# A change to a kernel

A Trainium2 kernel in Tile. Each change is traced through the code before it is run; then its result is given, and at the end why.

## The inputs

From the reference program:

~~~python
D_MODEL = 1024
BATCH = 1
SEQ = 512
DEPTH = 1
SSD_EXPAND = 2
D_INNER = SSD_EXPAND * D_MODEL
SSD_HEAD_DIM = 64
SSD_HEADS = D_INNER // SSD_HEAD_DIM
SSD_GROUPS = 8
D_STATE = 128
SSD_CONV = 4
SSD_CHUNK = 128
SSD_CONV_DIM = D_INNER + 2 * SSD_GROUPS * D_STATE
SSD_NORM_GROUP = D_INNER // SSD_GROUPS
ATTN_WINDOWS = (128, 512, 2048)
ATTN_DILATIONS = (1, 4, 16)
ATTN_N_GROUPS = 3
ATTN_HEADS_PER_GROUP = 8
ATTN_HEAD_DIM = 64
ATTN_BLOCK = 128
ATTN_WIDTH = ATTN_N_GROUPS * ATTN_HEADS_PER_GROUP * ATTN_HEAD_DIM
ATTN_OUT = ATTN_HEADS_PER_GROUP * ATTN_HEAD_DIM
D_FF = 2816
FFN_CONV = 3
EPS = 1e-6
IN_WIDTHS = (D_INNER, SSD_CONV_DIM, SSD_HEADS, ATTN_WIDTH, ATTN_WIDTH, ATTN_WIDTH, D_MODEL, D_MODEL)
IN_SPLITS = tuple(sum(IN_WIDTHS[:i + 1]) for i in range(len(IN_WIDTHS) - 1))
D_IN_PROJ = sum(IN_WIDTHS)
kernel_name = 'hybrid_ssd_dilated_attn_block'
_drawn_inputs = setup_inputs
def setup_inputs(seed: int = 0) -> dict:
    key = jax.random.key(seed)
    ks = jax.random.split(key, 20)
    f32 = jnp.float32
    def dense(k, shape, fan_in):
        return jax.random.normal(k, shape, f32) * fan_in ** -0.5
    def gain(k, shape):
        return 1.0 + 0.05 * jax.random.normal(k, shape, f32)
    x = jax.random.normal(ks[0], (BATCH, SEQ, D_MODEL), f32)
    norm1_g = gain(ks[1], (DEPTH, D_MODEL))
    w_in = dense(ks[2], (DEPTH, D_MODEL, D_IN_PROJ), D_MODEL)
    ssd_conv_w = dense(ks[3], (DEPTH, SSD_CONV, SSD_CONV_DIM), SSD_CONV)
    ssd_conv_b = 0.02 * jax.random.normal(ks[4], (DEPTH, SSD_CONV_DIM), f32)
    dt0 = jnp.exp(jax.random.uniform(ks[5], (DEPTH, SSD_HEADS), f32, math.log(1e-3), math.log(1e-1)))
    dt_bias = dt0 + jnp.log(-jnp.expm1(-dt0))
    a_log = jnp.log(jax.random.uniform(ks[6], (DEPTH, SSD_HEADS), f32, 1.0, 16.0))
    d_skip = 1.0 + 0.1 * jax.random.normal(ks[7], (DEPTH, SSD_HEADS), f32)
    ssd_norm_g = gain(ks[8], (DEPTH, D_INNER))
    w_ssd_proj = dense(ks[9], (DEPTH, D_INNER, D_MODEL), D_INNER)
    q_norm_g = gain(ks[10], (DEPTH, ATTN_HEAD_DIM))
    k_norm_g = gain(ks[11], (DEPTH, ATTN_HEAD_DIM))
    w_attn_proj = dense(ks[12], (DEPTH, ATTN_OUT, D_MODEL), ATTN_OUT)
    w_out = dense(ks[13], (DEPTH, D_MODEL, D_MODEL), D_MODEL)
    norm2_g = gain(ks[14], (DEPTH, D_MODEL))
    w_up = dense(ks[15], (DEPTH, D_MODEL, 2 * D_FF), D_MODEL)
    ffn_conv_w = dense(ks[16], (DEPTH, FFN_CONV, 2 * D_FF), FFN_CONV)
    ffn_conv_b = 0.02 * jax.random.normal(ks[17], (DEPTH, 2 * D_FF), f32)
    w_down = dense(ks[18], (DEPTH, D_FF, D_MODEL), D_FF)
    return {'x': x, 'norm1_g': norm1_g, 'w_in': w_in, 'ssd_conv_w': ssd_conv_w, 'ssd_conv_b': ssd_conv_b,
            'dt_bias': dt_bias, 'a_log': a_log, 'd_skip': d_skip, 'ssd_norm_g': ssd_norm_g,
            'w_ssd_proj': w_ssd_proj, 'q_norm_g': q_norm_g, 'k_norm_g': k_norm_g,
            'w_attn_proj': w_attn_proj, 'w_out': w_out, 'norm2_g': norm2_g, 'w_up': w_up,
            'ffn_conv_w': ffn_conv_w, 'ffn_conv_b': ffn_conv_b, 'w_down': w_down}
def setup_inputs(seed=0):
    import zlib
    import numpy as np
    out = dict(_drawn_inputs(seed))
    spreads = {}
    factors = {'ssd_conv_b': 3.782, 'q_norm_g': 8.0, 'k_norm_g': 8.0, 'ffn_conv_b': 4.343}
    for name, (base, spread) in spreads.items():
        noise = np.random.default_rng([zlib.crc32(name.encode()), seed]).standard_normal(out[name].shape)
        drawn = base * np.exp(spread * noise) if base else spread * noise
        out[name] = __import__('jax').numpy.asarray(drawn.astype(out[name].dtype))
    for name, factor in factors.items():
        out[name] = (out[name] * factor).astype(out[name].dtype)
    return out
~~~

## The kernel

This version passes the check below.

~~~python
from contextlib import ExitStack
import concourse.bass as bass
import concourse.tile as tile
from concourse import mybir
from concourse.masks import make_identity
from concourse._compat import with_exitstack
F32 = mybir.dt.float32
F32R = mybir.dt.float32r
AF = mybir.ActivationFunctionType
ALU = mybir.AluOpType
AX = mybir.AxisListType
PSUM = bass.MemoryType.PSUM
DRAM = bass.MemoryType.DRAM
P = 128
S = 512
NT = S // P
D = 1024
KD = D // P
EPS = 1e-6
NEG = -1.0e30
LAG = 2
ORDERED = lambda E: {E.PE, E.Activation, E.DVE}
Z0, XS0, B0, C0, DT0 = 0, 2048, 4096, 5120, 6144
Q0, K0, V0, GS0, GA0 = 6176, 7712, 9248, 10784, 11808
DFF = 2816
NF = DFF // P
@with_exitstack
def kernel_body(
    ctx: ExitStack,
    tc: tile.TileContext,
    x, norm1_g, w_in, ssd_conv_w, ssd_conv_b, dt_bias, a_log, d_skip, ssd_norm_g,
    w_ssd_proj, q_norm_g, k_norm_g, w_attn_proj, w_out, norm2_g, w_up,
    ffn_conv_w, ffn_conv_b, w_down, out,
):
    nc = tc.nc
    x, out = x[0], out[0]
    w_in, w_ssd_proj, w_attn_proj, w_out, w_up, w_down = (
        w[0] for w in (w_in, w_ssd_proj, w_attn_proj, w_out, w_up, w_down))
    def stt(o, a, s, b, op0, op1):
        nc.vector.scalar_tensor_tensor(o, a, s, b, op0=op0, op1=op1)
    def pool(name, side="left", bufs=1):
        return tc.tile_pool(name=name, bufs=bufs, side=side, reuse_waits="tile")
    cp = ctx.enter_context(pool("const"))
    wp = ctx.enter_context(pool("weights"))
    pp = ctx.enter_context(tc.tile_pool(name="psum", bufs=1, space=PSUM))
    dp = ctx.enter_context(tc.tile_pool(name="dram", bufs=1, space=DRAM))
    def bank(tag, name):
        return pp.tile([P, 512], F32, tag=tag, name=name, bufs={"mm": 4, "tr": 2, "aux": 2}[tag])
    def chan_piece(w, c0, n, k0=0, nk=KD):
        return w[k0 * P:(k0 + nk) * P, c0:c0 + n].rearrange("(k p) c -> p k c", p=P)
    pieces = []
    for g in range(3):
        for c0 in (V0, Q0, K0):
            pieces += [chan_piece(w_in, c0 + g * 512, 512, k, 2) for k in range(0, KD, 2)]
    for g in range(8):
        pieces += [chan_piece(w_in, c, P) for c in (
            B0 + g * P, C0 + g * P, XS0 + g * 256, XS0 + g * 256 + P, Z0 + g * 256, Z0 + g * 256 + P)]
    pieces += [chan_piece(w_in, c0 + m * P, P) for c0 in (GS0, GA0) for m in range(KD)]
    pieces += [chan_piece(w_attn_proj, m * 256, 256, 0, 4) for m in range(4)]
    pieces += [chan_piece(w_ssd_proj, m * 512, 512, k, 2) for m in range(2) for k in range(0, 16, 2)]
    pieces += [chan_piece(w_out, n * 512, 512, k, 2) for n in range(2) for k in range(0, KD, 2)]
    pieces += [chan_piece(w_up, i * DFF + m * P, P) for m in range(NF) for i in range(2)]
    pieces += [chan_piece(w_down, n * 512, 512, k, 2) for n in range(2) for k in range(0, NF, 2)]
    made = []
    used = [0]
    def make_piece():
        n = len(made)
        if n == len(pieces):
            return
        src = pieces[n]
        shape = [P, src.shape[1], src.shape[2]]
        raw = wp.tile(shape, F32, tag="raw", name=f"raw{n}", bufs=3)
        nc.sync.dma_start(raw, src)
        hi = wp.tile(shape, F32R, tag="whi", name=f"whi{n}", bufs=3)
        lo = wp.tile(shape, F32R, tag="wlo", name=f"wlo{n}", bufs=3)
        nc.scalar.copy(hi, raw)
        nc.vector.tensor_sub(lo, raw, hi.bitcast(F32))
        made.append((hi, lo))
    def next_piece(ahead=1):
        i = used[0]
        used[0] += 1
        while len(made) < min(i + 1 + ahead, len(pieces)):
            make_piece()
        return made[i]
    sides = []
    def tick():
        for s in list(sides):
            if s[1] > 0:
                s[1] -= 1
                continue
            try:
                s[1] = (next(s[0]) or 1) - 1
            except StopIteration:
                sides.remove(s)
    def start(gen, wait=0):
        sides.append([gen, wait])
    def finish():
        while sides:
            tick()
    def mm_chan(ps, w, xh, xl, c=0, n=P, nk=KD, t0=0, nt=S, ticks=True):
        hi, lo = w
        i, total = 0, 3 * nk
        for a, b in ((hi, xh), (hi, xl), (lo, xh)):
            for k in range(nk):
                nc.tensor.matmul(ps[:, t0:t0 + nt], a[:, k, c:c + n], b[:, k, t0:t0 + nt],
                                 start=(i == 0), stop=(i == total - 1))
                i += 1
                if ticks and i == 12 and total > 12:
                    tick()
    ET = mybir.EngineType
    ctx.enter_context(tc.manual_schedule(engines=ORDERED(ET)))
    ident = cp.tile([P, P], F32, tag="ident", name="ident")
    make_identity(nc, ident)
    ones = cp.tile([P, P], F32, tag="ones", name="ones")
    nc.vector.memset(ones, 1.0)
    nhalf = cp.tile([P, 1], F32, tag="nhalf", name="nhalf")
    nc.vector.memset(nhalf, -0.5)
    epsb = cp.tile([P, 1], F32, tag="epsb", name="epsb")
    nc.vector.memset(epsb, EPS)
    triu = cp.tile([P, P], F32, tag="triu", name="triu")
    nc.gpsimd.affine_select(out=triu, in_=ones, pattern=[[1, P]], compare_op=ALU.is_ge,
                            fill=0.0, base=0, channel_multiplier=-1)
    tril = cp.tile([P, P], F32, tag="tril", name="tril")
    nc.gpsimd.affine_select(out=tril, in_=ones, pattern=[[-1, P]], compare_op=ALU.is_ge,
                            fill=0.0, base=0, channel_multiplier=1)
    sc = cp.tile([P, 368], F32, tag="sc", name="sc")
    CW, CB, GS, FB, FW = 0, 128, 168, 192, 236
    qkg = cp.tile([P, 2], F32, tag="qkg", name="qkg")
    dsk = cp.tile([P, 16], F32, tag="dsk", name="dsk")
    acs = cp.tile([P, NT, 32], F32, tag="acs", name="acs")
    dtt = cp.tile([P, NT, 32], F32, tag="dtt", name="dtt")
    dtd = cp.tile([P, NT, 32], F32, tag="dtd", name="dtd")
    cdec = cp.tile([P, NT, 32], F32, tag="cdec", name="cdec")
    wdh = cp.tile([P, KD, 32], F32R, tag="wdh", name="wdh")
    wdl = cp.tile([P, KD, 32], F32R, tag="wdl", name="wdl")
    scr_a = dp.tile([32, S], F32, tag="scr_a", name="scr_a")
    scr_e = dp.tile([32, S], F32, tag="scr_e", name="scr_e")
    stat = dp.tile([S, 3, 16], F32, tag="stat", name="stat")
    scr_v = dp.tile([8, S], F32, tag="scr_v", name="scr_v")
    scr_r = dp.tile([8, S], F32, tag="scr_r", name="scr_r")
    scr_f = dp.tile([24, S], F32, tag="scr_f", name="scr_f")
    comb_cm = pool("comb")
    comb = comb_cm.__enter__()
    hT_cm = pool("hT")
    hT = hT_cm.__enter__()
    hh = hT.tile([P, KD, S], F32R, tag="hh", name="hh")
    hl = hT.tile([P, KD, S], F32R, tag="hl", name="hl")
    ap_cm = pool("attn_out", side="right")
    ap = ap_cm.__enter__()
    ah = ap.tile([P, 4, S], F32R, tag="ah", name="ah")
    al = ap.tile([P, 4, S], F32R, tag="al", name="al")
    yp_cm = pool("ssd_y", side="right")
    yp = yp_cm.__enter__()
    ysb = yp.tile([P, 16, S], F32, tag="ysb", name="ysb")
    def wide(b):
        return ysb[:, b:b + 2, :].rearrange("p a b -> p (a b)")
    def rstd(ss, rs, n):
        nc.vector.tensor_scalar(ss, ss, 1.0 / n, EPS, op0=ALU.mult, op1=ALU.add)
        nc.gpsimd.tensor_tensor(rs, ss, nhalf.broadcast_to(tuple(ss.shape)) if ss.shape[1] > 1 else nhalf, op=ALU.pow)
    def transpose_split(hn, t, name, oh, ol):
        for half in range(2):
            ps = bank("tr", f"tr_{name}{t}_{half}")
            for k in range(4):
                kk = half * 4 + k
                nc.tensor.transpose(ps[:, k * P:(k + 1) * P], hn[:, kk * P:(kk + 1) * P], ident)
            p3 = ps.rearrange("p (k t) -> p k t", k=4)
            o = (slice(None), slice(half * 4, half * 4 + 4), slice(t * P, (t + 1) * P))
            nc.scalar.copy(oh[o], p3)
            nc.vector.tensor_sub(ol[o], p3, oh[o].bitcast(F32))
    gbr = ysb[0:1, 14:16, :].rearrange("p a b -> p (a b)")
    nc.sync.dma_start(wide(0), x[0:P, :])
    nc.sync.dma_start(gbr, norm1_g)
    nc.sync.dma_start(wide(2), x[P:2 * P, :])
    make_piece()
    for t in range(2, NT):
        nc.sync.dma_start(wide(2 * t), x[t * P:(t + 1) * P, :])
    gb1 = []
    for i in range(2):
        ps = bank("aux", f"ps_gb{i}")
        nc.tensor.matmul(ps, ones[0:1, :], gbr[:, i * 512:(i + 1) * 512], start=True, stop=True)
        gb1.append(ps)
    for t in range(NT):
        xt, hn = wide(2 * t), wide(8 + 2 * (t % 2))
        ss = cp.tile([P, 1], F32, tag="ss", name=f"ss_{t}", bufs=4)
        rs = cp.tile([P, 1], F32, tag="rs", name=f"rs_{t}", bufs=4)
        nc.scalar.activation(wide(12), xt, AF.Square, accum_out=ss)
        rstd(ss, rs, D)
        for i in range(2):
            c = slice(i * 512, (i + 1) * 512)
            stt(hn[:, c], xt[:, c], rs, gb1[i], ALU.mult, ALU.mult)
        transpose_split(hn, t, "x", hh, hl)
    def params():
        r1, r2, r3, r4 = (ysb[:n, 12, i * P:(i + 1) * P] for i, n in enumerate((128, 108, 88, 44)))
        nc.sync.dma_start(r1, ssd_conv_w[0].rearrange("k (b p) -> (k b) p", p=P))
        o = 0
        for v, n in ((ssd_conv_b, 32), (norm1_g, 8), (ssd_norm_g, 16), (norm2_g, 8), (ffn_conv_b, 44)):
            nc.sync.dma_start(r2[o:o + n, :], v[0].rearrange("(b p) -> b p", p=P))
            o += n
        nc.sync.dma_start(r3, ffn_conv_w[0, 0:2].rearrange("k (b p) -> (k b) p", p=P))
        nc.sync.dma_start(r4, ffn_conv_w[0, 2].rearrange("(b p) -> b p", p=P))
        for j, v in enumerate((q_norm_g, k_norm_g)):
            for i in range(2):
                nc.sync.dma_start(qkg[i * 64:(i + 1) * 64, j:j + 1], v[0].unsqueeze(1))
        nc.vector.tensor_scalar(qkg[:, 0:1], qkg[:, 0:1], 0.125, None, op0=ALU.mult)
        for i in range(2):
            nc.sync.dma_start(dsk[i * 64:(i + 1) * 64, :],
                              d_skip[0].rearrange("(b i) -> i b", i=2)[i].partition_broadcast(64))
        yield 3
        ps = bank("tr", "ps_sc")
        o = 0
        for r, n in ((r1, 128), (r2, 108), (r3, 88), (r4, 44)):
            nc.tensor.transpose(ps[:, o:o + n], r, ident[:n, :n])
            o += n
        nc.vector.tensor_copy(sc, ps[:, :368])
    def time_steps():
        def small(i):
            return ysb[:, 13, i * P:(i + 1) * P] if i < 4 else ysb[:, 15, (i - 4) * P:(i - 3) * P]
        wdt = ysb[:, 14, 0:256].rearrange("p (k c) -> p k c", k=KD)
        nc.sync.dma_start(wdt, chan_piece(w_in, DT0, 32))
        dtb = cp.tile([32, 1], F32, tag="dtb", name="dtb")
        nc.sync.dma_start(dtb, dt_bias[0].unsqueeze(1))
        abc = cp.tile([P, 32], F32, tag="abc", name="abc")
        nc.sync.dma_start(abc, a_log[0].partition_broadcast(P))
        yield 2
        nc.scalar.copy(wdh, wdt)
        nc.vector.tensor_sub(wdl, wdt, wdh.bitcast(F32))
        nc.scalar.activation(abc, abc, AF.Exp)
        yield 1
        ps = bank("aux", "ps_dt")
        mm_chan(ps[:32, :], (wdh, wdl), hh, hl, n=32, ticks=False)
        dtr = ysb[0:32, 12, :]
        nc.scalar.activation(dtr, ps[:32, :], AF.Identity, bias=dtb, scale=1.0)
        yield 1
        ps = bank("aux", "ps_dtT")
        for c in range(NT):
            nc.tensor.transpose(ps[:, c * 32:(c + 1) * 32], dtr[:, c * P:(c + 1) * P], ident[:32, :32])
        v, e, r, s_, s2, h = (small(i) for i in range(6))
        nc.vector.tensor_copy(v, ps[:, :P])
        stt(e, v, -1.0, v, ALU.mult, ALU.max)
        nc.scalar.activation(e, e, AF.Exp, scale=-1.0)
        yield 1
        nc.vector.tensor_scalar(r, e, 2.0, None, op0=ALU.add)
        nc.vector.reciprocal(r, r)
        nc.vector.tensor_mul(s_, e, r)
        nc.vector.tensor_mul(s2, s_, s_)
        nc.vector.tensor_scalar(h, s2, 1.0 / 17, None, op0=ALU.mult)
        yield 1
        for d in (15, 13, 11, 9, 7, 5, 3):
            stt(h, h, 1.0 / d, s2, ALU.add, ALU.mult)
        stt(h, h, 1.0, s_, ALU.add, ALU.mult)
        yield 1
        nc.vector.tensor_scalar(v, v, 0.0, None, op0=ALU.max)
        dt2 = dtt.rearrange("p c h -> p (c h)")
        stt(dt2, h, 2.0, v, ALU.mult, ALU.add)
        av = small(6)
        stt(av.rearrange("p (c h) -> p c h", c=NT), dtt, -1.0, abc.unsqueeze(1).broadcast_to((P, NT, 32)),
            ALU.mult, ALU.mult)
        yield 1
        ps = bank("aux", "ps_acs")
        nc.tensor.matmul(ps[:, 0:P], triu, av, start=True, stop=True)
        nc.tensor.matmul(ps[:, P:2 * P], ones, av, start=True, stop=True)
        acs2 = acs.rearrange("p c h -> p (c h)")
        nc.vector.tensor_copy(acs2, ps[:, 0:P])
        nc.scalar.activation(cdec.rearrange("p c h -> p (c h)"), ps[:, P:2 * P], AF.Exp)
        dd, ea = small(1), small(2)
        nc.vector.tensor_sub(dd, ps[:, P:2 * P], acs2)
        nc.vector.tensor_scalar(dd, dd, 0.0, None, op0=ALU.min)
        nc.scalar.activation(dd, dd, AF.Exp)
        nc.vector.tensor_mul(dtd.rearrange("p c h -> p (c h)"), dt2, dd)
        nc.scalar.activation(ea, acs2, AF.Exp)
        yield 2
        ps = bank("aux", "ps_acsT")
        nc.tensor.transpose(ps[:, 0:P], acs2, ident)
        nc.tensor.transpose(ps[:, P:2 * P], ea, ident)
        at = ysb[:, 14, 256:512].rearrange("p (j l) -> p j l", j=2)
        nc.vector.tensor_copy(at, ps[:, :2 * P].rearrange("p (j l) -> p j l", j=2))
        for j, scr in enumerate((scr_a, scr_e)):
            for c in range(NT):
                nc.sync.dma_start(scr[:, c * P:(c + 1) * P], at[c * 32:(c + 1) * 32, j, :])
    start(params())
    start(time_steps(), 6)
    aa_cm = pool("attn_a", side="right")
    aa = aa_cm.__enter__()
    ab_cm = pool("attn_b", side="right")
    ab = ab_cm.__enter__()
    mneg = aa.tile([P, 3, P], F32, tag="mneg", name="mneg")
    for j, src in enumerate((triu, tril)):
        nc.vector.tensor_scalar(mneg[:, j, :], src, -NEG, NEG, op0=ALU.mult, op1=ALU.add)
    res4 = aa.tile([P, 4], F32, tag="res4", name="res4")
    nc.vector.reduce_sum(res4, ident.rearrange("p (a b) -> p b a", b=4), axis=AX.X)
    nc.vector.tensor_mul(mneg[:, 2, :].rearrange("p (a b) -> p a b", b=4),
                         tril.rearrange("p (a b) -> p a b", b=4),
                         res4.unsqueeze(1).broadcast_to((P, 32, 4)))
    nc.vector.tensor_scalar(mneg[:, 2, :], mneg[:, 2, :], -NEG, NEG, op0=ALU.mult, op1=ALU.add)
    kz = aa.tile([P, 4, 2, S], F32, tag="kz", name="kz")
    nc.gpsimd.memset(kz[64:128, :, 0, :], 0.0)
    nc.gpsimd.memset(kz[0:64, :, 1, :], 0.0)
    vts = [(aa, ab)[i].tile([P, NT, 512], F32, tag=f"vt{i}", name=f"vt{i}") for i in range(2)]
    qts = [(aa, ab)[i].tile([P, 4, S], F32, tag=f"qt{i}", name=f"qt{i}") for i in range(2)]
    sts = [comb.tile([P, NT, 2, 8], F32, tag=f"st{g}", name=f"st{g}") for g in range(3)]
    def tok(g, k, b, h):
        if g == 0:
            return h[:, k, b * P:(b + 1) * P]
        return h[:, k, :].rearrange("p (i q) -> p q i", q=4)[:, b, :]
    def proj_tok(g, name, fin):
        pss = [bank("mm", f"ps_{name}{b}") for b in range(NT)]
        for kq in range(4):
            hi, lo = next_piece()
            for b in range(NT):
                for j, (w, xx) in enumerate(((hi, hh), (hi, hl), (lo, hh))):
                    for k in range(2):
                        nc.tensor.matmul(pss[b], tok(g, kq * 2 + k, b, xx), w[:, k, :],
                                         start=(kq == 0 and j == 0 and k == 0),
                                         stop=(kq == 3 and j == 2 and k == 1))
                if kq == 3:
                    fin(b, pss[b])
                if b % 2:
                    tick()
    def norm_heads(which, g, b, ps):
        nm = f"{which}_{g}_{b}"
        qr = ab.tile([P, 512], F32, tag="qr", name=f"qr{nm}", bufs=4)
        nc.scalar.copy(qr, ps)
        sq = ab.tile([P, 512], F32, tag="qsq", name=f"qsq{nm}", bufs=1)
        nc.scalar.activation(sq, qr, AF.Square)
        ss = ab.tile([P, 8], F32, tag="qss", name=f"qss{nm}", bufs=4)
        nc.vector.reduce_sum(ss, sq.rearrange("p (h d) -> p h d", h=8), axis=AX.X)
        rs = ab.tile([P, 8], F32, tag="qrs", name=f"qrs{nm}", bufs=4)
        rstd(ss, rs, 64)
        def later():
            q3 = qr.rearrange("p (h d) -> p h d", h=8)
            nc.vector.tensor_mul(q3, q3, rs.unsqueeze(2).broadcast_to((P, 8, 64)))
            yield 1
            ps = bank("tr", f"ps_tq{nm}")
            for j in range(4):
                nc.tensor.transpose(ps[:, j * P:(j + 1) * P], qr[:, j * P:(j + 1) * P], ident)
            p3 = ps.rearrange("p (j t) -> p j t", j=4)
            bs = slice(b * P, (b + 1) * P)
            if which == 0:
                nc.scalar.activation(qts[g % 2][:, :, bs], p3, AF.Copy, scale=qkg[:, 0:1])
            else:
                nc.scalar.activation(kz[0:64, :, 0, bs], p3[0:64], AF.Copy, scale=qkg[0:64, 1:2])
                nc.vector.tensor_scalar(kz[64:128, :, 1, bs], p3[64:128], qkg[64:128, 1:2], None, op0=ALU.mult)
        start(later(), 1)
    pv = {}
    def chain(g, j, b, nb):
        nm = f"{g}_{j}_{b}"
        qt, vt, st = qts[g % 2], vts[g % 2], sts[g]
        nk = 2 if (g == 0 and b > 0) else 1
        n = nk * P
        k0 = (b - nk + 1) * P
        w = nb * 2 * n
        ps = bank("aux", f"ps_s{nm}")
        for i in range(nb):
            nc.tensor.matmul(ps[:, i * 2 * n:(i + 1) * 2 * n], qt[:, j, (b + i) * P:(b + i + 1) * P],
                             kz[:, j, :, k0 + i * P:k0 + i * P + n], start=True, stop=True)
        s = aa.tile([P, 512], F32, tag="s", name=f"s{nm}", bufs=3)
        s3 = s[:, :w].rearrange("p (r k) -> p r k", k=n)
        mk = mneg[:, 2] if g == 2 else mneg[:, 2 - nk:2].rearrange("p a k -> p (a k)")
        nc.vector.tensor_add(s3, ps[:, :w].rearrange("p (r k) -> p r k", k=n),
                             mk.unsqueeze(1).broadcast_to((P, 2 * nb, n)))
        top = aa.tile([P, 4], F32, tag="top", name=f"top{nm}", bufs=3)
        nc.vector.reduce_max(top[:, :2 * nb], s3, axis=AX.X)
        neg = aa.tile([P, 4], F32, tag="neg", name=f"neg{nm}", bufs=3)
        nc.vector.tensor_scalar(neg[:, :2 * nb], top[:, :2 * nb], -1.0, None, op0=ALU.mult)
        nc.vector.tensor_copy(st[:, b:b + nb, 0, 2 * j:2 * j + 2],
                              top[:, :2 * nb].rearrange("p (b h) -> p b h", h=2))
        for i in range(nb):
            for h in range(2):
                nc.scalar.activation(s3[:, 2 * i + h], s3[:, 2 * i + h], AF.Exp, bias=neg[:, 2 * i + h:2 * i + h + 1],
                                     accum_out=st[:, b + i, 1, 2 * j + h:2 * j + h + 1])
        yield LAG
        pst = bank("tr", f"ps_pt{nm}")
        for o in range(0, w, P):
            nc.tensor.transpose(pst[:, o:o + P], s[:, o:o + P], ident)
        pt = aa.tile([P, 512], F32, tag="pt", name=f"pt{nm}", bufs=2)
        if b % 2:
            nc.scalar.copy(pt[:, :w], pst[:, :w])
        else:
            nc.vector.tensor_copy(pt[:, :w], pst[:, :w])
        yield 1
        if b == 0:
            pv[g, j] = bank("aux", f"ps_pv{g}_{j}")
        pso = pv[g, j]
        for i in range(nb):
            for h in range(2):
                for kb in range(nk):
                    o = ((i * 2 + h) * nk + kb) * P
                    nc.tensor.matmul(pso[h * 64:(h + 1) * 64, (b + i) * P:(b + i + 1) * P],
                                     vt[:, b + i - nk + 1 + kb, (2 * j + h) * 64:(2 * j + h + 1) * 64],
                                     pt[:, o:o + P], start=(kb == 0), stop=(kb == nk - 1))
        if b + nb == NT:
            o = ysb[:, 4 + 4 * g + j, :]
            if g == 0:
                nc.vector.tensor_copy(o, pso)
            else:
                nc.vector.tensor_copy(o.rearrange("p (i q) -> p q i", q=4), pso.rearrange("p (q i) -> p q i", q=4))
            if j == 3:
                for c in range(NT):
                    dst = (stat[c * P:(c + 1) * P, g, :] if g == 0 else
                           stat.rearrange("(i q) g s -> q i g s", q=4)[c, :, g, :])
                    nc.sync.dma_start(dst, st[:, c].rearrange("p a h -> p (a h)"))
                if g == 2:
                    start(combine(), 1)
    def launch(g):
        nb = 1 if g == 0 else 2
        for j in range(4):
            for b in range(0, NT, nb):
                start(chain(g, j, b, nb))
                yield 1
    def combine():
        st = comb.tile([P, NT, 3, 2, 8], F32, tag="cst", name="cst")
        nc.sync.dma_start(st, stat.rearrange("(t p) g (a h) -> p t g a h", p=P, a=2))
        yield 2
        mx = comb.tile([P, NT, 8], F32, tag="mx", name="mx")
        nc.vector.tensor_max(mx, st[:, :, 0, 0, :], st[:, :, 1, 0, :])
        nc.vector.tensor_max(mx, mx, st[:, :, 2, 0, :])
        f = comb.tile([P, NT, 3, 8], F32, tag="f", name="f")
        for g in range(3):
            nc.vector.tensor_sub(f[:, :, g, :], st[:, :, g, 0, :], mx)
        nc.scalar.activation(f, f, AF.Exp)
        den = comb.tile([P, NT, 8], F32, tag="den", name="den")
        tmp = comb.tile([P, NT, 3, 8], F32, tag="tmp", name="tmp")
        for g in range(3):
            nc.vector.tensor_mul(tmp[:, :, g, :], f[:, :, g, :], st[:, :, g, 1, :])
        nc.vector.tensor_add(den, tmp[:, :, 0, :], tmp[:, :, 1, :])
        nc.vector.tensor_add(den, den, tmp[:, :, 2, :])
        nc.vector.reciprocal(den, den)
        for g in range(3):
            nc.vector.tensor_mul(f[:, :, g, :], f[:, :, g, :], den)
        yield 1
        ps = bank("tr", "ps_fT")
        for t in range(NT):
            nc.tensor.transpose(ps[:24, t * P:(t + 1) * P], f[:, t].rearrange("p g h -> p (g h)"), ident)
        ft = comb.tile([24, S], F32, tag="ft", name="ft")
        nc.vector.tensor_copy(ft, ps[:24, :])
        nc.sync.dma_start(scr_f, ft)
        yield 2
        fbs = {}
        def load(j, g):
            fbs[j, g] = comb.tile([P, S], F32, tag="fb", name=f"fb{j}_{g}", bufs=3)
            for i in range(2):
                r = g * 8 + 2 * j + i
                nc.sync.dma_start(fbs[j, g][i * 64:(i + 1) * 64, :], scr_f[r, :].partition_broadcast(64))
        for g in range(3):
            load(0, g)
        yield 2
        for j in range(4):
            acc = ysb[:, 4 + j, :]
            for g in range(3):
                num = ysb[:, 4 + 4 * g + j, :]
                nc.vector.tensor_mul(num, num, fbs[j, g])
                if g > 0:
                    nc.vector.tensor_add(acc, acc, num)
                if j < 3:
                    load(j + 1, g)
            nc.scalar.copy(ah[:, j, :], acc)
            yield 1
            nc.vector.tensor_sub(al[:, j, :], acc, ah[:, j, :].bitcast(F32))
            yield 1
    for g in range(3):
        proj_tok(g, f"v{g}_", lambda b, ps: nc.scalar.copy(vts[g % 2][:, b, :], ps))
        for which in (0, 1):
            proj_tok(g, f"qk{which}{g}_", lambda b, ps: norm_heads(which, g, b, ps))
        start(launch(g), 4)
    sa_cm = pool("ssd_a")
    late = {}
    def conv4(ps, blk, acc):
        nc.scalar.activation(acc, ps, AF.Identity, bias=sc[:, CB + blk:CB + blk + 1],
                             scale=sc[:, CW + 96 + blk:CW + 97 + blk])
        for sh in (1, 2, 3):
            i = CW + (3 - sh) * 32 + blk
            stt(acc[:, sh:], ps[:, :S - sh], sc[:, i:i + 1], acc[:, sh:], ALU.mult, ALU.add)
    decay = {}
    def load_decay(g):
        if g < 8:
            hs = slice(4 * g, 4 * g + 4)
            bc = late["b"].tile([P, 4, S], F32, tag="bc", name=f"bc_{g}", bufs=2)
            nc.sync.dma_start(bc, scr_a[hs, :].partition_broadcast(P))
            eb = late["b"].tile([P, 2, S], F32, tag="eb", name=f"eb_{g}", bufs=2)
            for i in range(2):
                nc.sync.dma_start(eb[i * 64:(i + 1) * 64],
                                  scr_e[hs, :].rearrange("(b i) l -> i b l", i=2)[i].partition_broadcast(64))
            decay[g] = bc, eb
    def ssd_side(g, bct, xst, zs, at):
        sp = late["b"]
        def T(tag, shape, bufs=1):
            return sp.tile(shape, F32, tag=tag, name=f"{tag}_{g}", bufs=bufs)
        hs = slice(4 * g, 4 * g + 4)
        mt, eb = decay[g]
        m4 = mt.rearrange("p h (c l) -> p h c l", c=NT)
        nc.vector.tensor_sub(m4, acs[:, :, hs].rearrange("p c h -> p h c").unsqueeze(3).broadcast_to((P, 4, NT, P)), m4)
        yield 1
        nc.scalar.activation(mt, mt, AF.Relu)
        nc.scalar.activation(mt, mt, AF.Exp, scale=-1.0)
        yield at["cb"]
        cbm = T("cbm", [P, NT, P])
        ps = bank("aux", f"ps_cb{g}")
        for c in range(NT):
            cs = slice(c * P, (c + 1) * P)
            nc.tensor.matmul(ps[:, cs], bct[:, 0, cs], bct[:, 1, cs], start=True, stop=True)
        nc.vector.tensor_mul(cbm, ps.rearrange("p (c l) -> p c l", c=NT),
                             triu.unsqueeze(1).broadcast_to((P, NT, P)))
        btok = T("btok", [P, 3, P])
        ps = bank("tr", f"ps_bt{g}")
        for c in range(3):
            nc.tensor.transpose(ps[:, c * P:(c + 1) * P], bct[:, 0, c * P:(c + 1) * P], ident)
        nc.scalar.copy(btok.rearrange("p c n -> p (c n)"), ps[:, :3 * P])
        yield 1
        nc.vector.tensor_mul(m4, m4, cbm.unsqueeze(1).broadcast_to((P, 4, NT, P)))
        yield at["x"]
        xdt = T("xdt", [P, NT, 4, 64])
        xdc = T("xdc", [P, 3, 4, 64])
        for hf in range(2):
            ps = bank("tr", f"ps_xt{g}_{hf}")
            for c in range(2):
                for j in range(2):
                    o = c * 256 + j * P
                    t0 = (2 * hf + c) * P
                    nc.tensor.transpose(ps[:, o:o + P], xst[:, j, t0:t0 + P], ident)
            p4 = ps.rearrange("p (c h d) -> p c h d", c=2, h=4)
            cc = slice(2 * hf, 2 * hf + 2)
            nc.vector.tensor_mul(xdt[:, cc], p4, dtt[:, cc, hs].unsqueeze(3).broadcast_to((P, 2, 4, 64)))
            n = 2 - hf
            cc = slice(2 * hf, 2 * hf + n)
            nc.vector.tensor_mul(xdc[:, cc], p4[:, :n], dtd[:, cc, hs].unsqueeze(3).broadcast_to((P, n, 4, 64)))
            yield 1
        prev = T("prev", [P, 3, 4, 64])
        for c in range(3):
            ps = bank("aux", f"ps_st{g}_{c}")
            nc.tensor.matmul(ps[:, :256], btok[:, c, :], xdc[:, c].rearrange("p h d -> p (h d)"),
                             start=True, stop=True)
            p3 = ps[:, :256].rearrange("p (h d) -> p h d", h=4)
            if c == 0:
                nc.vector.tensor_copy(prev[:, 0], p3)
            else:
                nc.vector.tensor_mul(prev[:, c], prev[:, c - 1],
                                     cdec[:, c, hs].unsqueeze(2).broadcast_to((P, 4, 64)))
                nc.vector.tensor_add(prev[:, c], prev[:, c], p3)
        yield at["y"]
        sq = T("sq", [P, 2, S])
        for j in range(2):
            b = 2 * g + j
            y = ysb[:, b, :]
            psy = bank("aux", f"ps_y{g}_{j}")
            for c in range(NT):
                cs = slice(c * P, (c + 1) * P)
                for i in range(2):
                    nc.tensor.matmul(psy[i * 64:(i + 1) * 64, cs], xdt[:, c, 2 * j + i, :],
                                     mt[:, 2 * j + i, cs], start=True, stop=True)
            pso = bank("aux", f"ps_o{g}_{j}")
            for c in range(1, NT):
                cs = slice(c * P, (c + 1) * P)
                nc.tensor.matmul(pso[:, cs], prev[:, c - 1, 2 * j:2 * j + 2, :].rearrange("p h d -> p (h d)"),
                                 bct[:, 1, cs], start=True, stop=True)
            stt(y, xst[:, j, :], dsk[:, b:b + 1], psy, ALU.mult, ALU.add)
            nc.vector.tensor_mul(sq[:, j, P:], pso[:, P:], eb[:, j, P:])
            nc.vector.tensor_add(y[:, P:], y[:, P:], sq[:, j, P:])
            nc.vector.tensor_mul(y, y, zs[:, j, :])
            nc.scalar.activation(sq[:, j, :], y, AF.Square)
            yield 2 - j
        load_decay(g + 2)
        nc.gpsimd.tensor_add(sq[:, 0, :], sq[:, 0, :], sq[:, 1, :])
        yield 2
        ps = bank("aux", f"ps_n{g}")
        nc.tensor.matmul(ps[0:1, :], ones[:, 0:1], sq[:, 0, :], start=True, stop=True)
        vv = T("vv", [1, S])
        nc.scalar.activation(vv, ps[0:1, :], AF.Identity, bias=epsb[0:1], scale=1.0 / 256)
        nc.sync.dma_start(scr_v[g], vv)
        yield 2
        rv = T("rv", [P, NT], 2)
        nc.sync.dma_start(rv, scr_v[g].rearrange("(p c) -> p c", c=NT))
        yield 2
        nc.gpsimd.tensor_tensor(rv, rv, nhalf.broadcast_to((P, NT)), op=ALU.pow)
        nc.sync.dma_start(scr_r[g].rearrange("(p c) -> p c", c=NT), rv)
    def silus(*tiles):
        for o in tiles:
            nc.scalar.activation(o, o, AF.Silu)
        yield 1
    normal = {"cb": 5, "x": 2, "y": 2}
    tiles = {}
    def branch_tiles(g):
        tiles[g] = [late["a"].tile([P, 2, S], F32, tag=t, name=f"{t}_{g}", bufs=2) for t in ("bct", "xst", "zs")]
    for g in range(8):
        if g > 0:
            branch_tiles(g)
        if g > 1:
            side = ssd_side(g, *tiles[g], normal if g > 2 else {"cb": 1, "x": 1, "y": 2})
            start(side, 0 if g > 2 else 6)
        banks = []
        for i in range(6):
            w = next_piece()
            banks.append(bank("mm", f"ps_ssd{g}_{i}"))
            mm_chan(banks[i], w, hh, hl)
            if (g, i) == (0, 1):
                ab_cm.__exit__(None, None, None)
                late["a"] = sa_cm.__enter__()
                branch_tiles(0)
            if (g, i) != (0, 0):
                bct, xst, zs = tiles[g]
                for k in ((0, 1) if (g, i) == (0, 1) else (i,)):
                    if k < 2:
                        conv4(banks[k], 16 + 8 * k + g, bct[:, k, :])
                    elif k < 4:
                        conv4(banks[k], 2 * g + k - 2, xst[:, k - 2, :])
                    else:
                        nc.scalar.copy(zs[:, k - 4, :], banks[k])
            if i % 2 and g > 0:
                start(silus(tiles[g][i // 2]), 1)
            tick()
            if (g, i) == (1, 1):
                assert not any(s[0].__name__ in ("chain", "launch") for s in sides)
                aa_cm.__exit__(None, None, None)
                sb_cm = pool("ssd_b", side="right")
                late["b"] = sb_cm.__enter__()
                load_decay(0)
                load_decay(1)
                start(ssd_side(0, *tiles[0], {"cb": 1, "x": 1, "y": 1}), 1)
                start(ssd_side(1, *tiles[1], {"cb": 5, "x": 2, "y": 1}), 2)
                start(silus(*tiles[0]), 1)
    def gate(m, o):
        w = next_piece()
        ps = bank("mm", f"ps_gate{m}")
        mm_chan(ps, w, hh, hl)
        nc.scalar.activation(o, ps, AF.Sigmoid)
        tick()
    early = [late["a"].tile([P, 2, S], F32, tag=t, name=f"{t}_gate", bufs=2) for t in ("bct", "xst", "zs")]
    for m in range(6):
        gate(m, early[m // 2][:, m % 2, :])
    finish()
    sb_cm.__exit__(None, None, None)
    gp_cm = pool("gates", side="right")
    gp = gp_cm.__enter__()
    gt = gp.tile([P, 16, S], F32, tag="gt", name="gt")
    for i in range(3):
        nc.gpsimd.tensor_copy(gt[:, 2 * i:2 * i + 2, :], early[i])
    sa_cm.__exit__(None, None, None)
    for m in range(6, 16):
        if m < 14:
            g = m - 6
            rr = gp.tile([P, S], F32, tag="rr", name=f"rr{g}", bufs=2)
            nc.sync.dma_start(rr, scr_r[g].partition_broadcast(P))
            for b in (2 * g, 2 * g + 1):
                stt(ysb[:, b, :], ysb[:, b, :], sc[:, GS + b:GS + b + 1], rr, ALU.mult, ALU.mult)
        gate(m, gt[:, m, :])
    for m2 in range(4):
        w = next_piece()
        for j in range(2):
            m = 2 * m2 + j
            ps = bank("mm", f"ps_ap{m}")
            mm_chan(ps, w, ah, al, c=j * P, nk=4)
            nc.vector.tensor_mul(gt[:, 8 + m, :], gt[:, 8 + m, :], ps)
    hT_cm.__exit__(None, None, None)
    comb_cm.__exit__(None, None, None)
    mp_cm = pool("merged")
    mp = mp_cm.__enter__()
    mh = mp.tile([P, KD, S], F32R, tag="mh", name="mh")
    ml = mp.tile([P, KD, S], F32R, tag="ml", name="ml")
    with pool("ysplit") as sp:
        splits = {}
        def split_y(n):
            if n not in splits and n < 16:
                splits[n] = []
                for k in range(2):
                    b = (n % 8) * 2 + k
                    yh = sp.tile([P, S], F32R, tag="yh", name=f"yh{n}_{k}", bufs=6)
                    yl = sp.tile([P, S], F32R, tag="yl", name=f"yl{n}_{k}", bufs=6)
                    nc.scalar.copy(yh, ysb[:, b, :])
                    nc.vector.tensor_sub(yl, ysb[:, b, :], yh.bitcast(F32))
                    splits[n].append((yh, yl))
            return splits.get(n)
        for m4 in range(2):
            pss = [bank("mm", f"ps_sp{m4}_{j}") for j in range(4)]
            for k2 in range(8):
                hi, lo = next_piece()
                ys = split_y(8 * m4 + k2)
                split_y(8 * m4 + k2 + 1)
                for j in range(4):
                    cs = slice(j * P, (j + 1) * P)
                    for i, (w, xi) in enumerate(((hi, 0), (hi, 1), (lo, 0))):
                        for k in range(2):
                            nc.tensor.matmul(pss[j], w[:, k, cs], ys[k][xi],
                                             start=(k2 == 0 and i == 0 and k == 0),
                                             stop=(k2 == 7 and i == 2 and k == 1))
            for j in range(4):
                m = m4 * 4 + j
                nc.vector.tensor_mul(gt[:, m, :], gt[:, m, :], pss[j])
                nc.vector.tensor_add(gt[:, m, :], gt[:, m, :], gt[:, 8 + m, :])
                nc.scalar.copy(mh[:, m, :], gt[:, m, :])
                nc.vector.tensor_sub(ml[:, m, :], gt[:, m, :], mh[:, m, :].bitcast(F32))
    gp_cm.__exit__(None, None, None)
    yp_cm.__exit__(None, None, None)
    ap_cm.__exit__(None, None, None)
    x1_cm = pool("x1", side="right")
    x1p = x1_cm.__enter__()
    x1 = x1p.tile([P, NT, D], F32, tag="x1", name="x1")
    h2h = x1p.tile([P, KD, S], F32R, tag="h2h", name="h2h")
    h2l = x1p.tile([P, KD, S], F32R, tag="h2l", name="h2l")
    nc.sync.dma_start(x1, x.rearrange("(t p) d -> p t d", p=P))
    def mm_tok(xh, xl, nk, name, fin, last):
        pss = [bank("mm", f"ps_{name}{b}") for b in range(NT)]
        def part(b, k0, w):
            for j, (ww, xx) in enumerate(((w[0], xh), (w[0], xl), (w[1], xh))):
                for k in range(2):
                    nc.tensor.matmul(pss[b], xx[:, k0 + k, b * P:(b + 1) * P], ww[:, k, :],
                                     start=(k0 == 0 and j == 0 and k == 0),
                                     stop=(k0 == nk - 2 and j == 2 and k == 1))
        for k0 in range(0, nk - 2 * last, 2):
            w = next_piece()
            for b in range(NT):
                part(b, k0, w)
        ws = [next_piece() for _ in range(last)]
        for b in range(NT):
            for i, w in enumerate(ws):
                part(b, nk - 2 * last + 2 * i, w)
            fin(b, pss[b])
            tick()
    np_cm = pool("norm2", side="right")
    n2 = np_cm.__enter__()
    gb2 = n2.tile([P, D], F32, tag="gb2", name="gb2")
    nc.sync.dma_start(gb2, norm2_g[0].partition_broadcast(P))
    sums = n2.tile([P, NT, 2], F32, tag="sums", name="sums")
    def add_x1(nh):
        def fin(b, ps):
            cs = slice(nh * 512, (nh + 1) * 512)
            xb = x1[:, b, :]
            nc.vector.tensor_add(xb[:, cs], xb[:, cs], ps)
            junk = n2.tile([P, 512], F32, tag="junk", name=f"junk{nh}_{b}", bufs=2)
            nc.scalar.activation(junk, xb[:, cs], AF.Square, accum_out=sums[:, b, nh:nh + 1])
            if nh == 0:
                return
            ss = n2.tile([P, 1], F32, tag="ss2", name=f"ss2_{b}", bufs=4)
            rs = n2.tile([P, 1], F32, tag="rs2", name=f"rs2_{b}", bufs=4)
            nc.vector.tensor_add(ss, sums[:, b, 0:1], sums[:, b, 1:2])
            rstd(ss, rs, D)
            hn = n2.tile([P, D], F32, tag="hn", name=f"hn{b}", bufs=2)
            for i in range(2):
                c = slice(i * 512, (i + 1) * 512)
                stt(hn[:, c], xb[:, c], rs, gb2[:, c], ALU.mult, ALU.mult)
            def later():
                yield 1
                transpose_split(hn, b, "h", h2h, h2l)
            start(later(), 1)
        return fin
    mm_tok(mh, ml, KD, "wo0_", add_x1(0), 1)
    mm_tok(mh, ml, KD, "wo1_", add_x1(1), 2)
    ff_cm = pool("ffn")
    act_cm = pool("act")
    def conv3(ps, blk, name):
        acc = late["f"].tile([P, S], F32, tag="facc", name=f"facc{name}", bufs=3)
        nc.scalar.activation(acc, ps, AF.Identity, bias=sc[:, FB + blk:FB + blk + 1],
                             scale=sc[:, FW + 88 + blk:FW + 89 + blk])
        for sh in (1, 2):
            i = FW + (2 - sh) * 44 + blk
            stt(acc[:, sh:], ps[:, :S - sh], sc[:, i:i + 1], acc[:, sh:], ALU.mult, ALU.add)
        return acc
    for m in range(NF):
        ws = [next_piece(), next_piece()] if m == 0 else None
        blocks = [bank("mm", f"ps_u{m}_{i}") for i in range(2)]
        if m == 0:
            for half in range(2):
                for i in range(2):
                    mm_chan(blocks[i], ws[i], h2h, h2l, t0=half * 256, nt=256, ticks=False)
                    if half == 0:
                        tick()
                        tick()
            assert not sides
            np_cm.__exit__(None, None, None)
            mp_cm.__exit__(None, None, None)
            late["f"] = ff_cm.__enter__()
            late["act"] = act_cm.__enter__()
            act_h = late["act"].tile([P, NF, S], F32R, tag="acth", name="acth")
            act_l = late["act"].tile([P, NF, S], F32R, tag="actl", name="actl")
        for i in range(2):
            if m > 0:
                mm_chan(blocks[i], next_piece(), h2h, h2l)
            acc = conv3(blocks[i], m + NF * i, f"{m}_{i}")
            if i == 0:
                nc.scalar.activation(acc, acc, AF.Silu)
                gate_acc = acc
            else:
                nc.vector.tensor_mul(acc, acc, gate_acc)
                nc.scalar.copy(act_h[:, m, :], acc)
                nc.vector.tensor_sub(act_l[:, m, :], acc, act_h[:, m, :].bitcast(F32))
    def store(nh):
        def fin(b, ps):
            cs = slice(nh * 512, (nh + 1) * 512)
            nc.vector.tensor_add(x1[:, b, cs], x1[:, b, cs], ps)
            nc.sync.dma_start(out[b * P:(b + 1) * P, cs], x1[:, b, cs])
        return fin
    for nh in range(2):
        mm_tok(act_h, act_l, NF, f"wd{nh}_", store(nh), 2)
    act_cm.__exit__(None, None, None)
    ff_cm.__exit__(None, None, None)
    x1_cm.__exit__(None, None, None)
_INS = ['x', 'norm1_g', 'w_in', 'ssd_conv_w', 'ssd_conv_b', 'dt_bias', 'a_log', 'd_skip', 'ssd_norm_g',
        'w_ssd_proj', 'q_norm_g', 'k_norm_g', 'w_attn_proj', 'w_out', 'norm2_g', 'w_up',
        'ffn_conv_w', 'ffn_conv_b', 'w_down']
_OUTS = [((1, 512, 1024), 'float32')]
def kernel(**inputs):
    import numpy as _np
    import concourse.bacc as _bacc
    import concourse.tile as _tile
    from concourse import mybir as _mybir
    from concourse.bass_utils import run_bass_kernel_spmd as _run
    nc = _bacc.Bacc("TRN2", target_bir_lowering=False, num_devices=1)
    arrays, args = {}, []
    for name in _INS:
        a = _np.ascontiguousarray(inputs[name])
        arrays[f"in_{name}_dram"] = a
        args.append(nc.dram_tensor(f"in_{name}_dram", a.shape, _mybir.dt.from_np(a.dtype), kind="ExternalInput").ap())
    for i, (shape, dtype) in enumerate(_OUTS):
        dt = _mybir.dt.from_np(_np.dtype(dtype))
        args.append(nc.dram_tensor(f"out_{i}_dram", shape, dt, kind="ExternalOutput").ap())
    with _tile.TileContext(nc) as tc:
        kernel_body(tc, *args)
    r = _run(nc, [arrays], core_ids=[0])
    return r.results[0]["out_0_dram"]
~~~

## The check

Each version is built for the chip and then run in the instruction-level simulator with its race detector on. The run must end, and the outputs must be finite and agree with the reference within bounds. A version can fail by a data race, a semaphore race, a deadlock, NaN or inf, wrong values, a read of memory that it has not written, or a refusal by the build. The simulator fills memory that was never written with NaN and refuses most reads of bytes that still belong to an earlier tile. Tile gives a tile its slot at its first write; tiles of one tag take their slots in the order in which the code first writes them, while other ready work may be reordered; a deadlock over slots is found when the kernel is built.

## Change 1, to the kernel above

~~~diff
--- before.py
+++ after.py
@@ -76,7 +76,7 @@
         nc.scalar.copy(hi, raw)
         nc.vector.tensor_sub(lo, raw, hi.bitcast(F32))
         made.append((hi, lo))
-    def next_piece(ahead=1):
+    def next_piece(ahead=2):
         i = used[0]
         used[0] += 1
         while len(made) < min(i + 1 + ahead, len(pieces)):
@@ -179,7 +179,7 @@
         ps = bank("aux", f"ps_gb{i}")
         nc.tensor.matmul(ps, ones[0:1, :], gbr[:, i * 512:(i + 1) * 512], start=True, stop=True)
         gb1.append(ps)
-    for t in range(NT):
+    def first_norm(t):
         xt, hn = wide(2 * t), wide(8 + 2 * (t % 2))
         ss = cp.tile([P, 1], F32, tag="ss", name=f"ss_{t}", bufs=4)
         rs = cp.tile([P, 1], F32, tag="rs", name=f"rs_{t}", bufs=4)
@@ -188,7 +188,8 @@
         for i in range(2):
             c = slice(i * 512, (i + 1) * 512)
             stt(hn[:, c], xt[:, c], rs, gb1[i], ALU.mult, ALU.mult)
-        transpose_split(hn, t, "x", hh, hl)
+    def first_tokens(t):
+        transpose_split(wide(8 + 2 * (t % 2)), t, "x", hh, hl)
     def params():
         r1, r2, r3, r4 = (ysb[:n, 12, i * P:(i + 1) * P] for i, n in enumerate((128, 108, 88, 44)))
         nc.sync.dma_start(r1, ssd_conv_w[0].rearrange("k (b p) -> (k b) p", p=P))
@@ -302,11 +303,13 @@
         if g == 0:
             return h[:, k, b * P:(b + 1) * P]
         return h[:, k, :].rearrange("p (i q) -> p q i", q=4)[:, b, :]
-    def proj_tok(g, name, fin):
+    def proj_tok(g, name, fin, before=None):
         pss = [bank("mm", f"ps_{name}{b}") for b in range(NT)]
         for kq in range(4):
             hi, lo = next_piece()
             for b in range(NT):
+                if g == 0 and kq == 0 and before:
+                    before(b)
                 for j, (w, xx) in enumerate(((hi, hh), (hi, hl), (lo, hh))):
                     for k in range(2):
                         nc.tensor.matmul(pss[b], tok(g, kq * 2 + k, b, xx), w[:, k, :],
@@ -457,8 +460,15 @@
             yield 1
             nc.vector.tensor_sub(al[:, j, :], acc, ah[:, j, :].bitcast(F32))
             yield 1
+    def before_v(b):
+        if b == 0:
+            first_norm(0)
+            first_norm(1)
+        first_tokens(b)
+        if b + 2 < NT:
+            first_norm(b + 2)
     for g in range(3):
-        proj_tok(g, f"v{g}_", lambda b, ps: nc.scalar.copy(vts[g % 2][:, b, :], ps))
+        proj_tok(g, f"v{g}_", lambda b, ps: nc.scalar.copy(vts[g % 2][:, b, :], ps), before_v)
         for which in (0, 1):
             proj_tok(g, f"qk{which}{g}_", lambda b, ps: norm_heads(which, g, b, ps))
         start(launch(g), 4)
~~~

### Trace

**Step 1. The diff, hunk by hunk.**
- `next_piece(ahead=2)`: up to two pieces beyond the current one are made. This touches tags `raw`, `whi` and `wlo`, `bufs=3` each.
- The `for t in range(NT)` loop becomes `first_norm(t)`. It touches `ysb` blocks 0-7 (x), 8-11 (hn) and 12-13 (squares), both `aux` banks of `gb1`, and tags `ss`/`rs`.
- `first_tokens(t)`: `transpose_split` from `wide(8 + 2 * (t % 2))` into `hh`/`hl`, through `tr` banks.
- `proj_tok` gains `before`, called at g = 0, kq = 0 for each b.
- `before_v` orders the norms and transposes, and is passed for the V projections.

**Step 2. Are `hh`/`hl` written before they are read?** For g = 0, `tok` returns `h[:, k, b * P:(b + 1) * P]`, so matmuls of block b read token block b only. By hand:
- b = 0 emits norm 0, norm 1, tokens 0, norm 2, then the matmuls of block 0.
- b = 1 emits tokens 1, norm 3, then matmuls.
- b = 2 and b = 3 emit tokens 2 and tokens 3.

At kq = 1..3 all four blocks are written. Groups 1 and 2 run after that. The inner `before(b)` closes this.

**Step 3. Is an hn buffer overwritten early?** Norm 2 writes `wide(8)`, which is read by tokens 0. The code traces `first_tokens(b)` before `first_norm(b + 2)`, so Tile sees write-after-read. Norm 3 against tokens 1 on `wide(10)` goes the same way.

**Step 4. Do the side generators now collide with the norms?** `params` loads `ysb[:n, 12, ...]`, and `wide(12)` is the squares' output. The first `tick()` of g = 0 is under `if b % 2`, at b = 1. By then norm 3 is already traced, so the parameter loads come after the last square. `time_steps` starts with wait 6 and loads `ysb[:, 14, 0:256]` over `gbr`, whose reading matmuls are traced far earlier. Its matmuls read all of `hh`, more than six ticks in, while tokens 3 is traced before the second tick. No wrong data here.

**Step 5. PSUM slots at the start.** `gb1` holds both `aux` banks until norm 3. The next `aux` user is `ps_dt`, several ticks later. The `tr` banks are used by transposes only, each evacuated at once. `pss` takes the four `mm` banks. Nothing on PE between those needs a fifth. The move also adds no tile, so space does not grow.

**Step 6. `ahead=2` with a single piece in use.** Call i makes pieces to i + 2. Piece i + 2 needs the slot of i - 1. With one call per piece consumed, every matmul of i - 1 is already traced when it is made, so PE can reach them without the new copy. This fits the projections, the SSD loop, the gates, `split_y` and the `k0` loops. At the first call, pieces 0, 1, 2 fill exactly three slots.

**Step 7. Where are two pieces taken before either is used?** The line is `ws = [next_piece() for _ in range(last)]` in `mm_tok` with last = 2, and `[next_piece(), next_piece()] if m == 0`. Count the pieces: attention 9 × 4 = 36, SSD 48 (84), gates 16 (100), attention projection 4 (104), `w_ssd_proj` 16 (120), `w_out` 8 (128). So "wo1_" uses 124 to 127: its loop takes 124 and 125, and `ws` takes 126 and 127.
- The call for 126 makes until `len(made)` = 129, so it adds 128, in the slot of 125, whose matmuls are all traced.
- The call for 127 makes until 130, so it adds 129. Slots now hold 126, 127 and 128, so `whi129` must wait for `whi126`.

With the old ahead = 1 the second call stopped at 128, exactly three live pieces.

**Step 8. Does waiting for 126 close a cycle?** Each `part(b, ...)` for b = 0..3 reads piece 126, so its release needs `part(3, ...)`. The engines named by `ORDERED` (PE, Activation, DVE) keep traced order. The Activation copy into `whi129` is traced before the b loop, so it blocks Activation until PE passes `part(3)`. Is anything on PE before `part(3)` dependent on later Activation work?
- After b = 0: `fin` traces the `Square` into `sums[:, 0, 1:2]`, then `rstd`, the `stt` into `hn0`, and `start(later(), 1)`. The tick takes the wait from 1 to 0.
- After b = 1: the tick runs `yield 1`, leaving 0.
- After b = 2: the tick resumes `later` and traces `transpose_split(hn, 0, ...)` on PE.
- Only then comes `part(3, ...)`.

The transposes need `hn0`, which needs `rs`, which needs the `Square` accumulated on Activation. That `Square` sits behind the copy to `whi129`. The copy waits for `part(3)`, which sits behind the transposes on PE. The cycle is closed. The DVE `tensor_sub` into `wlo129` is likewise ahead of the DVE work for `hn0`; it would close the same cycle alone.

**Step 9. Could the slot come from elsewhere?** Piece 127 is also read by `part(3)`, and 128 is first used in the FFN, later still. No schedule that keeps the traced order frees a slot. The Trainium skill's ScalarE/VectorE queue rule in its PSUM page, strict FIFO, means nothing passes the blocked copy on the chip either.

**Step 10. The other double takes.** "wo0_" has last = 1 and is safe. At m = 0 of the FFN, the second call (129) wants 131 in the slot of 128, which is read until half = 1. The pending transposes emitted by ticks depend on `hn` traced before that copy, but their own `tr` evacuations follow it, so this place may stall too. "wd0_" has last = 2, but its `tick()` has no side work and the matmuls use banks already held, so PE can reach `part(3)`.

**Step 11. Weighing.** The reordered first norm holds up: coverage, buffer reuse and ticks all close. The deeper prefetch does not, because "wo1_" holds two unused pieces while making a fourth in three slots. With ordered engines this is a cycle on every schedule, and a slot deadlock is found when the kernel is built. Deadlock is the forecast.

Verdict before the run: it deadlocks (chance of passing: 4 in 100).

### Result

The version deadlocked.

~~~text
DeadlockException: Deadlock detected!
Tile whi129_6772 (needed by I-6774, InstTensorCopy from kernel.py::76) is waiting for a slot of tag 'whi' of pool 'weights' (bufs=3); all of that tag's slots are held by whi126_6706, whi127_6736, whi128_6766.
Tile raw132_7058 (needed by I-7059, InstDMACopy from kernel.py::73) is waiting for a slot of tag 'raw' of pool 'weights' (bufs=3); all of that tag's slots are held by raw129_6770, raw130_6896, raw131_6902.
If the tiles on a line above must be live at the same time, raise bufs= for their tag or give some of them another tag.
  line 824, in kernel: with _tile.TileContext(nc) as tc:
~~~

## Trying a fix

Steps 7 and 8 found it: `whi129` waits in `whi` (bufs=3), held by 126, 127 and 128. The `raw132` line is the backlog behind that copy: 129 to 131 hold `raw`. Step 10's double take at `m == 0` is the same slip, so both second calls need ahead 1.

~~~diff
--- before.py
+++ after.py
@@ -719,5 +719,5 @@
             for b in range(NT):
                 part(b, k0, w)
-        ws = [next_piece() for _ in range(last)]
+        ws = [next_piece(2 - i) for i in range(last)]
         for b in range(NT):
             for i, w in enumerate(ws):
@@ -765,5 +765,5 @@
         return acc
     for m in range(NF):
-        ws = [next_piece(), next_piece()] if m == 0 else None
+        ws = [next_piece(), next_piece(1)] if m == 0 else None
         blocks = [bank("mm", f"ps_u{m}_{i}") for i in range(2)]
         if m == 0:
~~~

The call for 127 now stops at 128; the call for 128 makes 129 and 130 after `part(3)` is traced, and the call for 129 makes none. "wd0_" and "wd1_" follow the same count. Every new piece then waits only for matmuls traced earlier, and single takes keep ahead 2. No tile or byte is added. What remains is a fault in the moved norms that the build's deadlock hid; slots and `ysb` blocks recount clean. Chance of passing: 92 in 100.

The patched version passed the check.

The run confirms that the patched version builds and passes the check; it was not run on a chip. The patch cures the fault and keeps the moved norm and `ahead=2` at single takes. It gives up one piece of lookahead at the second of two takes, also in "wd0_", where step 10's argument finds no cycle. "wd1_" does not follow that count: it takes 183 to 193, and its call for 191 has already made the last piece, 193, so both calls in `ws` make none, with or without the patch. The fault in the moved norms that the try named as what remains was only a possibility, and the run showed none. No run tested the `m == 0` hunk alone, so its need is not proven by a run.

## Why change 1 failed

The deciding rule comes from the code: a tag has `bufs=3` slots, and `ORDERED` keeps PE, Activation and DVE in traced order, so a copy must not wait for a reader that depends on work traced behind that copy. Before the change, `ahead=1` protected both double takes, as the second call stopped at three live pieces.

On a chip. The build stops while the instructions are being ordered, so no program exists and nothing reaches a chip.

The trace in hindsight. The verdict of deadlock was right, and steps 7 and 8 decided it.

Step 10 left the second fault at "may stall", which was weaker than the code allows. Piece 131 needs the slot of 128; its last matmuls, in half 1, read tokens 256 to 511 of `h2h`/`h2l`, whose evacuations are traced in the half 0 ticks, behind the copy to `whi131`. By the code that closes a cycle too; no run showed it. The patched version does not have it. The pass also settles, for the simulator, the doubts about the moved first norm.

To carry over. When prefetch depth is raised over a fixed-`bufs` tag, count the live pieces wherever several are taken before the first is used. Then check whether, on engines kept in traced order, the slot's last reader waits for work traced behind the new piece's copy.
